# A change to a kernel

A Trainium2 kernel in Tile. Each change is traced through the code before it is run; then its result is given, and at the end why.

## The inputs

From the reference program:

~~~python
D_MODEL = 2048
BATCH = 1
SEQ = 256
DEPTH = 2
CHUNK = 64
Q_BLOCK = 128
HEAD_DIM = 128
N_HEADS = D_MODEL // HEAD_DIM
SB_HEADS = N_HEADS // 2
DIFF_HEADS = N_HEADS - SB_HEADS
SB_DIM = HEAD_DIM
DIFF_QK_DIM = HEAD_DIM // 2
DIFF_V_DIM = HEAD_DIM
ROT_DIM = DIFF_QK_DIM // 4
ROPE_THETA = 500000.0
SB_WIDTH = SB_HEADS * SB_DIM
DIFF_QK_WIDTH = DIFF_HEADS * 2 * DIFF_QK_DIM
DIFF_V_WIDTH = DIFF_HEADS * DIFF_V_DIM
MIX_WIDTH = SB_WIDTH + DIFF_V_WIDTH
IN_WIDTH = 3 * SB_WIDTH + 2 * DIFF_QK_WIDTH + DIFF_V_WIDTH
D_FF = (-(-8 * D_MODEL // 3) + 255) // 256 * 256
EPS = 1e-6
kernel_name = "stickbreak_diffattn_hybrid_encoder"
_drawn_inputs = setup_inputs
def setup_inputs(seed: int = 0) -> dict:
    key = jax.random.key(seed)
    ks = jax.random.split(key, 16)
    f32 = jnp.float32
    def nrm(k, shape, fan_in):
        return jax.random.normal(k, shape, f32) * (fan_in ** -0.5)
    def gain(k, shape):
        return 1.0 + 0.02 * jax.random.normal(k, shape, f32)
    return {
        "x": jax.random.normal(ks[0], (BATCH, SEQ, D_MODEL), f32),
        "w_in": nrm(ks[1], (DEPTH, D_MODEL, IN_WIDTH), D_MODEL),
        "w_o": nrm(ks[2], (DEPTH, MIX_WIDTH, D_MODEL), MIX_WIDTH),
        "sb_out_norm": gain(ks[3], (DEPTH, SB_HEADS, SB_DIM)),
        "diff_subln": gain(ks[4], (DEPTH, DIFF_HEADS, DIFF_V_DIM)),
        "lambda_q1": 0.1 * jax.random.normal(ks[5], (DEPTH, DIFF_QK_DIM), f32),
        "lambda_k1": 0.1 * jax.random.normal(ks[6], (DEPTH, DIFF_QK_DIM), f32),
        "lambda_q2": 0.1 * jax.random.normal(ks[7], (DEPTH, DIFF_QK_DIM), f32),
        "lambda_k2": 0.1 * jax.random.normal(ks[8], (DEPTH, DIFF_QK_DIM), f32),
        "pre_mix_norm": gain(ks[9], (DEPTH, D_MODEL)),
        "post_mix_norm": gain(ks[10], (DEPTH, D_MODEL)),
        "pre_ffn_norm": gain(ks[11], (DEPTH, D_MODEL)),
        "post_ffn_norm": gain(ks[12], (DEPTH, D_MODEL)),
        "w_gate": nrm(ks[13], (DEPTH, D_MODEL, D_FF), D_MODEL),
        "w_up": nrm(ks[14], (DEPTH, D_MODEL, D_FF), D_MODEL),
        "w_down": nrm(ks[15], (DEPTH, D_FF, D_MODEL), D_FF),
    }
def setup_inputs(seed=0):
    import zlib
    import numpy as np
    out = dict(_drawn_inputs(seed))
    spreads = {}
    factors = {'sb_out_norm': 3.381, 'diff_subln': 4.005, 'post_ffn_norm': 3.664}
    for name, (base, spread) in spreads.items():
        noise = np.random.default_rng([zlib.crc32(name.encode()), seed]).standard_normal(out[name].shape)
        drawn = base * np.exp(spread * noise) if base else spread * noise
        out[name] = __import__('jax').numpy.asarray(drawn.astype(out[name].dtype))
    for name, factor in factors.items():
        out[name] = (out[name] * factor).astype(out[name].dtype)
    return out
~~~

## The kernel

This version passes the check below. Parts that the changes do not touch are left out, as marked.

~~~python
import math
from contextlib import ExitStack, nullcontext
import concourse.bass as bass
import concourse.tile as tile
from concourse import mybir
from concourse._compat import with_exitstack
from concourse.masks import make_identity
F32 = mybir.dt.float32
F32R = mybir.dt.float32r
BF16 = mybir.dt.bfloat16
AF = mybir.ActivationFunctionType
ALU = mybir.AluOpType
AX = mybir.AxisListType
PSUM = bass.MemoryType.PSUM
P = 128
D = 2048
S = 256
L = 2
NT = S // P
KT = D // P
NH = 8
FF = 5632
CW = 512
EPS = 1e-6
NEG = -1e30
LOOKAHEAD = 4
PACE = 2
DEFER_ACT = 7
URGENT = 50
# ... lines 30 to 38 stand in the diff
FORMS_AT = {(2, 1): 2, (2, 3): 3}
SEVEN = (2, 4, 5, 6)
FIRST_SEVEN = (6,)
FIRST_ORDER = (0, 1, 3, 2, 7, 4, 6, 5)
NEXT_SEVEN = (5, 6)
MORE_SEVEN = (2, 3, 4, 5, 6)
HELPED_ONCE = (2, FF // CW - 1)
# ... lines 46 to 69 left out
def weight_order():
    order = []
    def queue(*blocks):
        order.append(blocks)
        return len(order) - 1
    def queue_pair(name, l, kp, c):
        return queue((name, l, 2 * kp, c), (name, l, 2 * kp + 1, c))
    roles = {}
    def queue_phase(key, name, l, kps, cc):
        for some in in_twos(kps):
            roles[queue(*((name, l, 2 * kp + 1, cc[1]) for kp in some))] = "u1", key, some
            for kp in some:
                roles[queue(*((name, l, 2 * kp, c) for c in cc))] = "first", key, (kp,)
        for some in in_twos(kps):
# ... lines 84 to 90 stand in the diff
            if n:
                queue_phase(("in", l, n), "w_in", l, IN_SEVENS[n], (ca, cb))
            for kp in IN_PLAIN[n]:
# ... lines 94 to 106 stand in the diff
                lay["up"][c, kp] = queue_pair("w_up", l, kp, c)
                if kp in gate_sevens(c):
                    sevens.add(lay["up"][c, kp])
        for half in range(2):
            cc = (2 * half, 2 * half + 1)
            order_d = [(c, kp) for kp in range(FF // P // 2) for c in cc]
            if half == 1 and l + 1 < L:
                order_d[-len(DOWN_LATE) :] = DOWN_LATE
            for c, kp in order_d:
                lay["down"][c, kp] = queue_pair("w_down", l, kp, c)
# ... lines 117 to 123 stand in the diff
    out = np.zeros((len(order), P, 2 * CW), np.float32)
    for i, (o, blocks) in enumerate(zip(out, order)):
        by_block = o.reshape(P, 2, CW).transpose(1, 0, 2)
        for j, (name, l, k, c) in enumerate(blocks):
            by_block[j] = inputs[name][l, k * P : (k + 1) * P, c * CW : (c + 1) * CW]
    return out
class Rooms:
    PASSING = ("a", "ah", "al", "w", "ra", "rb")
    SUMS = ("sh", "sl")
# ... lines 133 to 145 left out
    def tile(self, *args, **kw):
        for tags, pool in ((self.PASSING, self.passing), (self.SUMS, self.sums), (self.LATE, self.late)):
            if kw["tag"] in tags:
                return pool.tile(*args, **kw)
        return self.lasting.tile(*args, **kw)
# ... lines 151 to 169 left out
):
    nc = tc.nc
    const = ctx.enter_context(tc.tile_pool(name="const", bufs=1))
    small = ctx.enter_context(tc.tile_pool(name="small", bufs=4))
    wpool = ctx.enter_context(tc.tile_pool(name="wpool", bufs=1))
    ps = ctx.enter_context(tc.tile_pool(name="ps", bufs=1, space=PSUM))
    def acc_bank(name):
        return ps.tile([P, CW], F32, tag="acc", bufs=4, name=name)
    def bank(name):
        return ps.tile([P, CW], F32, tag="b", bufs=3, name=name)
    def last_bank(name):
        return ps.tile([P, CW], F32, tag="o", bufs=1, name=name)
# ... lines 182 to 188 stand in the diff
        for c in range(1, FF // CW):
            for n in (1, 2)[: 1 if c in HELPED_ONCE else 2]:
                helped[lay["gate"][c, gate_order(c)[n]]] = n == 1
    newest_seven = [None]
    jobs = []
    jobs_to = []
    for i in range(len(order)):
        role, _, kps = roles.get(i, (None, None, None))
        parts = 1 + len(kps[1]) if role == "last g1" else {"u1": 0, "first": 2}.get(role, 1)
        jobs += [(i, n) for n in range(parts)]
        jobs_to.append(len(jobs))
    ready = {}
    blocks, kept_u1 = {}, {}
    raws, loads = [], []
    fed = [0]
    def fetch(upto):
        while len(raws) < min(upto, len(stream)):
            i = len(raws)
            for j in range(i, min(i + EARLY + 1, mix_raw[3])):
                if j in sevens and j not in sums:
                    summed(j)
            if i in sevens:
                raws.append(sums[i])
                continue
            if i + 1 in sevens:
                g = mix_raw[0].tile([P, 2, CW], F32, tag="G", bufs=mix_raw[1], name=f"G{i}")
                with not_ahead(i):
                    loads.append(nc.sync.dma_start(g, stream[i]))
                raws.append(g)
                continue
            role, key, kps = roles.get(i, (None, None, None))
# ... lines 220 to 241 stand in the diff
    def summed(i):
        sums[i] = mix_raw[0].tile([P, 2, CW], F32, tag="T", bufs=mix_raw[2], name=f"T{i}")
        with not_ahead(i):
            loads.append(nc.sync.dma_start(sums[i], stream[i]))
        nc.gpsimd.dma_start(sums[i][:, 0, :], stream[i - 1][:, 0, :], accum_op=ALU.add)
    mix_pool = [None]
    mix_raw = [None, 0, 0, 0]
    def mixed_weights(i):
# ... lines 250 to 271 stand in the diff
        t2 = u[:, 1, :]
        nc.vector.tensor_tensor(out=t2, in0=t2, in1=u[:, 0, :], op=ALU.subtract)
        nc.vector.tensor_tensor(out=g, in0=g, in1=t2.unsqueeze(1).to_broadcast([P, 2, CW]), op=ALU.add)
        split(th2, tl2, t2)
        split(th[:, 0:2, :], tl[:, 0:2, :], g)
        t2 = th2, tl2
        return {"b22": b22, "t1": t1, "t2": t2, "t3": t3, "t4": t4}
    def split_tile(nm):
        hi = wpool.tile([P, 2, CW], F32R, tag="hi", bufs=6, name=f"hi{nm}")
        return hi, wpool.tile([P, 2, CW], F32R, tag="lo", bufs=6, name=f"lo{nm}")
    def rest_of(lo, src, hi):
        with behind():
            rests.append(nc.vector.tensor_tensor(out=lo, in0=src, in1=hi.bitcast(F32), op=ALU.subtract))
    def first_part(i, n, key, kp):
        raw, u1 = raws[i], kept_u1[key, kp]
        mine = blocks.setdefault((key, kp), {})
        hi, lo = split_tile(f"{i}_{n}")
        if n == 0:
            nc.vector.tensor_tensor(out=raw[:, 1, :], in0=raw[:, 0, :], in1=raw[:, 1, :], op=ALU.add)
            nc.scalar.activation(hi, raw, AF.Copy)
            nc.vector.tensor_tensor(out=u1[:, 1, :], in0=u1[:, 0, :], in1=raw[:, 1, :], op=ALU.subtract)
            rest_of(lo, raw, hi)
            names = "g0", "t1"
        else:
            nc.vector.tensor_tensor(out=raw[:, 1, :], in0=raw[:, 0, :], in1=u1[:, 1, :], op=ALU.add)
            for j, src in enumerate((u1[:, 1, :], raw[:, 1, :])):
# ... lines 298 to 300 left out
        for j, name in enumerate(names):
            mine[name] = hi[:, j, :], lo[:, j, :]
    def second_part(i, n, key, kps, every):
        raw = raws[i]
        hi, lo = split_tile(f"{i}_{n}")
        if n == 0:
            for j, kp in enumerate(kps):
                t2 = kept_u1[key, kp][:, 1, :]
                nc.vector.tensor_tensor(out=t2, in0=raw[:, j, :], in1=t2, op=ALU.add)
            src, hi, lo = (part[:, 0 : len(kps), :] for part in (raw, hi, lo))
            names = [(kp, "g1") for kp in kps]
        else:
            src = kept_u1[key, every[n - 1]]
# ... lines 314 to 316 left out
        for j, (kp, name) in enumerate(names):
            blocks[key, kp][name] = hi[:, j, :], lo[:, j, :]
    def feed(upto):
        fetch(upto)
        feed_jobs(jobs_to[min(upto, len(stream)) - 1])
    def feed_jobs(upto):
        while fed[0] < min(upto, len(jobs)):
            i, n = jobs[fed[0]]
            fetch(i + 1)
            raw = raws[i]
            fed[0] += 1
            if i in roles:
                role, key, kps = roles[i]
                if role == "first":
                    first_part(i, n, key, kps[0])
# ... lines 332 to 338 stand in the diff
            nc.scalar.activation(hi, raw, AF.Copy)
            ready[i] = (hi, lo)
            if i in helped:
                rest = nc.gpsimd.tensor_tensor(out=lo, in0=raw, in1=hi.bitcast(F32), op=ALU.subtract)
                if helped[i]:
                    tc.add_manual_dep(rest.ins, newest_seven[0].ins.name, AFTER, reason="the shared port")
                continue
            rest_of(lo, raw, hi)
    def rounded_next():
        i = jobs[fed[0]][0]
        fetch(i + 1)
        raw = raws[i]
        hi = wpool.tile([P, 2, CW], F32R, tag="hi", bufs=6, name=f"hi{i}")
        nc.scalar.activation(hi, raw, AF.Copy)
        lo = wpool.tile([P, 2, CW], F32R, tag="lo", bufs=6, name=f"lo{i}")
        ready[i] = (hi, lo)
        fed[0] += 1
        def rest(eng=nc.vector):
            r = eng.tensor_tensor(out=lo, in0=raw, in1=hi.bitcast(F32), op=ALU.subtract)
            if eng is nc.vector:
                rests.append(r)
# ... lines 360 to 362 left out
    held = [None, 0]
    follows, newest_rest = {}, {}
    def in_row(i):
        return tc.issue_after(follows[i].ins) if i in follows else nullcontext()
    def behind():
        if held[1] == 0:
            return nullcontext()
        held[1] -= 1
        return tc.issue_after(held[0].ins)
    def after_rests():
        return tc.issue_after(rests[-1].ins)
    def in_turn():
        return tc.issue_after(loads[-1].ins)
    def weights(i, ahead):
        feed_jobs(jobs_to[i] + ahead)
        return ready[i]
# ... lines 379 to 384 left out
    kept = ctx.enter_context(tc.tile_pool(name="kept", bufs=1, space=bass.MemoryType.DRAM))
# ... lines 386 to 392 left out
    def put_away(nm, n):
        if n == 0:
            away.append(kept.tile([P, NT, D], F32, name=f"away_{nm}"))
# ... lines 396 to 399 left out
    def late_room(shape, name, dtype=F32):
        return rooms.tile(shape, dtype, tag="late", name=name)
    def early_room(shape, name, dtype=F32):
        return rooms.tile(shape, dtype, tag="early", name=name)
# ... lines 404 to 410 left out
    idle = wpool.tile([P, CW], BF16, tag="lo", bufs=6, name="idle")
# ... lines 412 to 494 left out
    def rest_of_x(pb, t, cg, g0, tiles, js=range(4)):
# ... lines 496 to 506 left out
    def transposed(t, g0, tiles, cols=range(4)):
# ... lines 508 to 512 left out
        return [x_pool[0].tile([P, 2, S], F32R, tag="xT", bufs=KT, name=f"{nm}_{k}") for k in range(KT)]
    def squares_of(t, pool, nm, part, hs, behind=None):
# ... lines 515 to 520 left out
    def inv_rms(t, pool, nm, parts=None, part=None):
        ss = small.tile([P, 1], F32, tag="ssx", name=f"ssx_{nm}_{t}")
        if part is None:
            part = part_sums(t, nm)
# ... lines 525 to 536 left out
    def banks_for(n, ticks, held=False):
# ... lines 538 to 558 left out
    def unit(accs, stat, i, kp, toks, first, last, ahead=LOOKAHEAD):
        hi, lo = weights(i, ahead)
        for kk in range(2):
            tick()
            k = 2 * kp + kk
            for t in toks:
                st = stat[k]
                sh, sl = st[:, 0, t * P : (t + 1) * P], st[:, 1, t * P : (t + 1) * P]
                a = accs[t]
                nc.tensor.matmul(a, sh, hi[:, kk, :], start=first and kk == 0, stop=False, skip_group_check=open_sums[0])
                nc.tensor.matmul(a, sh, lo[:, kk, :], start=False, stop=False, skip_group_check=open_sums[0])
                nc.tensor.matmul(a, sl, hi[:, kk, :], start=False, stop=last and kk == 1, skip_group_check=open_sums[0])
    def squared(pool, src, ssm, c, t, nm):
        junk = pool.tile([P, CW], F32, tag="t2", name=f"jm_{nm}_{t}_{c}")
        nc.scalar.activation(junk, src, AF.Square, accum_out=ssm[t][:, c : c + 1])
    def gained(src, mg, gpost, c, t):
        nc.vector.tensor_tensor(out=mg[t, c // 2][:, c % 2, :], in0=src, in1=gpost[:, c * CW : (c + 1) * CW], op=ALU.mult)
    def shared_added(acc, mg, c, t):
        m = mg[t, c // 2][:, c % 2, :]
        nc.vector.tensor_tensor(out=m, in0=acc, in1=m, op=ALU.add)
        return m
    def evac_sum(pool, acc, mg, ssm, gpost, c, t, nm, summed=False):
# ... lines 581 to 583 left out
    def root_of(ssm, t, nm):
        tot = small.tile([P, 6], F32, tag="tot", name=f"tot_{nm}_{t}")
        three, most, half, ms, u, r = (tot[:, j : j + 1] for j in range(6))
# ... lines 587 to 597 left out
    def rescaled(mg, t, c, r):
        sl = x_part(t, c * CW, CW)
        nc.vector.scalar_tensor_tensor(out=sl, in0=mg[t, c // 2][:, c % 2, :], scalar=r, in1=sl, op0=ALU.mult, op1=ALU.add)
    def rescale(mg, ssm, t, nm, then=None, newest=None):
# ... lines 602 to 611 left out
        for c in range(4):
            if halves and c == 0:
                continue
            if halves and c == 3:
                for a in (0, CW // 2):
                    sl = x_part(t, c * CW + a, CW // 2)
# ... lines 618 to 631 left out
    def norm_pair(pool, ob, mix, mixed, h0, gcol, nm):
# ... lines 633 to 639 left out
        on = pool.tile([P, 4, P], F32, tag="t2", name=f"on_{nm}")
# ... lines 641 to 650 left out
        if nm[0] == "d":
            both = early_room([P, 2, 2, S], f"mix_{nm}", F32R)
        for j in range(2):
            mix[h0 + j] = both[:, j] if nm[0] == "d" else pool.tile([P, 2, S], F32R, tag="mixs", bufs=NH, name=f"mix_{nm}_{j}")
# ... lines 655 to 670 left out
    def attend(pool, kind, l, g, st, mix, mixed):
        for hp in range(2):
# ... lines 673 to 688 left out
            g0 = (64 if kind == "sb" else 80) + l * NH + h0
            yield from norm_pair(pool, ob, mix, mixed, h0 + (0 if kind == "sb" else NH), g0, nm)
    def stick_weights(pool, l, g, st):
        q, k = st["q"], st["k"]
        for hp in range(2):
# ... lines 694 to 720 left out
            ah = pool.tile([P, 2 * (S + P)], F32R, tag="ah", bufs=1, name=f"ah_{nm}")
            nc.scalar.activation(ah, a, AF.Copy)
            al = pool.tile([P, 2 * (S + P)], F32R, tag="al", bufs=1, name=f"al_{nm}")
# ... lines 724 to 818 left out
    def opening(pool, accs, xT, stats, sums_of, settle):
        xr = []
        def load():
            kp = len(xr)
            xr.append(pool.tile([P, 2, S], F32, tag="tok", name=f"xr{kp}"))
# ... lines 824 to 835 left out
        xr.append(pool.tile([P, 2, S], F32, tag="tok", name="xr0"))
# ... lines 837 to 839 left out
        both = []
        for i in range(2):
            both.append((
                wpool.tile([P, 2, CW], F32, tag="raw", bufs=4, name=f"raw{i}"),
                wpool.tile([P, 2, CW], F32R, tag="hi", bufs=6, name=f"hi{i}"),
                wpool.tile([P, 2, CW], F32R, tag="lo", bufs=6, name=f"lo{i}"),
# ... lines 846 to 861 left out
        for kp in range(KT // 2):
# ... lines 863 to 876 left out
    def first_stats(pool, rs):
        parts = []
        for t in range(NT):
            for h in range(0, 4, 2):
                both = early_room([P, 2, CW], f"x0_{t}_{h}")
# ... lines 882 to 893 left out
    def eight_in(accs, xT, l, cc, kp, toks, first, last, ahead=LOOKAHEAD):
# ... lines 895 to 902 left out
    def pair_forms(pool, spool, bufs, tiles, kp, nm, **kw):
        f = pool.tile([P, 2, S], F32, tag="t2", name=f"f{nm}_{kp}")
        for kk in range(2):
            st = tiles[2 * kp + kk]
            nc.vector.tensor_tensor(out=f[:, kk, :], in0=st[:, 0, :].bitcast(F32), in1=st[:, 1, :].bitcast(F32), op=ALU.add)
        return token_sums(pool, spool, bufs, f[:, 0, 0:P], f[:, 1, 0:P], f[:, 0, P:S], f[:, 1, P:S], f"{nm}_{kp}", **kw)
    def mixer_in(pool, l, rs, xT, mix, mixed, began):
        heads = {}
        forms, forms_o = {}, {}
        mix_pool[0] = pool.sums
        def sums_of(kp):
            forms[kp] = pair_forms(pool, pool.sums, len(IN_SEVENS[-1]), xT, kp, f"in{l}")
        for n, cc in enumerate(PAIRS):
            banks = began[0] if n == 0 and began else four_banks(n == 0, [f"in{l}_{c}_{t}" for t in range(NT) for c in cc])
            alone = n == len(PAIRS) - 1
            toks = {}
            def settle(t):
                with tc.high_priority(offset=URGENT):
                    for col, c in enumerate(cc):
# ... lines 922 to 924 left out
                        if kind in (2, 5):
                            if t == 0:
                                st["half"] = pool.tile([P, NT, CW], F32, tag="v", bufs=2, name=f"v{l}_{c}")
                            nc.scalar.activation(st["half"][:, t, :], src, AF.Copy, scale=rs[t][:, 0:1])
                            if t == 1:
                                st["v"] = st["half"]
                            continue
# ... lines 932 to 937 left out
            def flip(c, toks):
# ... lines 939 to 943 left out
                key = "q" if kind in (0, 3) else "k"
                tT = st[key] = pool.tile([P, 4, S], F32, tag="qk", bufs=4, name=f"{key}T{l}_{c}")
                for t in range(NT):
# ... lines 947 to 951 left out
                    nc.scalar.copy(tT[:, :, t * P : (t + 1) * P], pb.rearrange("p (h q) -> p h q", h=4))
                    yield 2
                st[key + "done"] = True
                if "qdone" in st and "kdone" in st:
                    if kind < 3:
                        start(stick_weights(pool, l, g, st))
                        start(attend(pool, "sb", l, g, st, mix, mixed))
                    else:
                        start(diff_weights(pool, l, g, st, ((range(4), 0),)))
                        start(diff_weights(pool, l, g, st, ((range(2), 1), (range(2, 4), 1))), 4)
                        start(attend(pool, "df", l, g, st, mix, mixed))
            if n == 0 and l == 0:
                opening(pool, banks, xT, first_stats(pool, rs), sums_of, settle)
# ... lines 965 to 971 stand in the diff
                    phased(banks, forms, xT, ("in", l, n), IN_SEVENS[n], [w[:, i, :] for i in range(3)])
                for j, kp in enumerate(kps):
                    last = j == len(kps) - 1
                    if n == 0 and 2 <= j < 4:
                        sums_of(j - 2)
                    if (n, j) in FORMS_AT:
                        sums_of(FORMS_AT[n, j])
                    if n == 0 and 3 <= j < 7:
                        put_away(f"in{l}", j - 3)
                    if n == 0 and j < 3:
                        continue
                    if n == 0 and j == 3:
                        for t in range(NT):
                            squares_of(t, pool, f"in{l}", began[1][t], (2, 3), began[2])
                        rs += [inv_rms(t, pool, f"in{l}", part=began[1][t]) for t in range(NT)]
                        scales(rs)
                    if last:
                        for t in range(NT):
                            eight_in(banks, xT, l, cc, kp, (t,), False, last)
                            settle(t)
                    else:
                        eight_in(banks, xT, l, cc, kp, range(NT), False, last)
                    if ahead and heads[0, 1].keys() >= {"qdone", "kdone"}:
                        kp = ahead.pop(0)
                        forms_o[kp] = pair_forms(pool, pool, 4, mix, kp, f"o{l}", tags=("tok", "tok"))
                for kp in ahead:
                    run_until(lambda: mixed >= {2 * kp, 2 * kp + 1})
                    forms_o[kp] = pair_forms(pool, pool, 4, mix, kp, f"o{l}", tags=("tok", "tok"))
# ... lines 1000 to 1005 left out
    def phased(banks, sums, tiles, key, kps, w):
        x11, x12, x21, x22 = banks
        job = next(n for n, (i, _) in enumerate(jobs) if roles.get(i, (0, 0))[:2] == ("first", key))
        def products(kp, *names):
            feed_jobs(job + 6 + next(n for n, left in enumerate(unread) if left))
            a11, a12, a22 = pair_blocks(tiles, kp)
            s1, s2, s3, s4 = sums[kp]
            todo = {
                "g0": (x11, a11), "t1": (x12, s1), "t2": (x22, s2), "t3": (x21, s3),
                "g1": (x11, a12), "b22": (x12, s4), "t4": (x21, a22),
            }
            for name in names:
# ... lines 1018 to 1021 left out
                product(bank, stat, blocks[key, kp][name], name not in begun, False)
                begun.add(name)
# ... lines 1024 to 1027 left out
        for kp in kps:
# ... lines 1029 to 1031 left out
        for some in in_twos(kps):
            tile_of.update({(kp, "g1"): len(unread) for kp in some})
            unread.append(len(some))
        for kp in kps:
            tile_of.update({(kp, name): len(unread) for name in ("b22", "t4")})
            unread.append(2)
        unread.append(1)
        def both(*names):
# ... lines 1040 to 1042 left out
        for two in in_twos(kps[:-2]):
            for names in (("g0", "t1"), ("t2", "t3")):
                for kp in two:
                    products(kp, *names)
        p1, p7, v1 = w
        both("g0")
        with tc.high_priority(offset=URGENT):
            nc.scalar.copy(p1, x11)
        both("t2")
        with tc.high_priority(offset=URGENT):
            nc.vector.tensor_tensor(out=v1, in0=x22, in1=p1, op=ALU.subtract)
        both("t3")
        with tc.high_priority(offset=URGENT):
            nc.scalar.copy(p7, x21)
            nc.vector.tensor_tensor(out=x21, in0=x21, in1=v1, op=ALU.subtract)
        both("t1")
        with tc.high_priority(offset=URGENT):
            nc.vector.tensor_tensor(out=x12, in0=x12, in1=v1, op=ALU.add)
            nc.vector.tensor_tensor(out=x22, in0=x12, in1=p7, op=ALU.subtract)
        for kp in kps:
# ... lines 1063 to 1067 left out
    def pair_blocks(tiles, kp):
        e, o = tiles[2 * kp], tiles[2 * kp + 1]
        return (e[:, 0, 0:P], e[:, 1, 0:P]), (o[:, 0, 0:P], o[:, 1, 0:P]), (o[:, 0, P:S], o[:, 1, P:S])
    def load_gain(pool, v, nm, gp=None):
        if gp is None:
            gp = pool.tile([P, D], F32, tag="gpost", bufs=1, name=f"gpost_{nm}")
# ... lines 1074 to 1077 left out
    def product(a, stat, moving, first, last):
        sh, sl = stat
        hi, lo = moving
        nc.tensor.matmul(a, sh, hi, start=first, stop=False, skip_group_check=open_sums[0])
        nc.tensor.matmul(a, sh, lo, start=False, stop=False, skip_group_check=open_sums[0])
        return nc.tensor.matmul(a, sl, hi, start=False, stop=last, skip_group_check=open_sums[0])
    def token_sums(pool, spool, bufs, a11, a12, a21, a22, nm, tags=("sh", "sl")):
        s = pool.tile([P, 4, P], F32, tag="t2", name=f"s{nm}")
        nc.vector.tensor_tensor(out=s[:, 0, :], in0=a21, in1=a22, op=ALU.add)
        nc.vector.tensor_tensor(out=s[:, 1, :], in0=s[:, 0, :], in1=a11, op=ALU.subtract)
        nc.vector.tensor_tensor(out=s[:, 2, :], in0=a21, in1=a11, op=ALU.subtract)
        nc.vector.tensor_tensor(out=s[:, 3, :], in0=a12, in1=s[:, 1, :], op=ALU.subtract)
        if spool is None:
# ... lines 1091 to 1098 stand in the diff
    def seven_products(banks, extra, sums, a11, a12, a22, hi, lo, m, first, last):
        s1, s2, s3, s4 = sums
        p1, p6, p7, q5 = extra
        todo = (
            (p1, a11, (hi[:, 0, :], lo[:, 0, :]), first, last),
            (banks[0], a12, (hi[:, 1, :], lo[:, 1, :]), False, False),
            (q5, s1, m["t1"], first, last),
            (banks[1], s4, m["b22"], False, False),
            (p6, s2, m["t2"], first, last),
            (p7, s3, m["t3"], first, last),
            (banks[2], a22, m["t4"], False, False),
        )
        for n, job in enumerate(todo):
            if n % 2 == 0:
                tick()
            newest_seven[0] = product(*job)
    def shared_part(extra, w):
        p1, p6, p7, q5 = extra
        nc.scalar.copy(w[0], p1)
        nc.vector.tensor_tensor(out=w[1], in0=p6, in1=w[0], op=ALU.subtract)
        nc.vector.tensor_tensor(out=w[2], in0=p7, in1=w[1], op=ALU.subtract)
        nc.vector.tensor_tensor(out=w[1], in0=q5, in1=w[1], op=ALU.add)
        return nc.vector.tensor_tensor(out=w[3], in0=q5, in1=w[2], op=ALU.subtract)
    def lo_last(banks, tiles, ws, kp, toks, first, last, kks=range(2)):
        for kk in kks:
            st = tiles[2 * kp + kk]
            for t in toks:
                tick()
                stat = (st[:, 0, t * P : (t + 1) * P], st[:, 1, t * P : (t + 1) * P])
                two = banks[2 * t : 2 * t + 2]
                for part, j, n in ((1, 0, 0), (0, 0, 1), (0, 1, 2)):
                    for a, w in zip(two, ws):
                        nc.tensor.matmul(a, stat[part], w[j][:, kk, :], start=first and kk + n == 0, stop=last and kk == 1 and n == 2)
    def passage(pool, accs, extra, mg, ssm, gpost, nm, g0, xT, idx, late_unit, names, eight):
        def last_units(t, some):
# ... lines 1134 to 1159 stand in the diff
            rests_next = [rounded_next()]
            gain(3, 0)
            r = [next(root)]
            rescaled(mg, 0, 0, r[0])
            last_units(1, (2,))
            pb = [turned_x(0, 0)]
            last_units(1, (3, 4, 5))
            rests_next.append(rounded_next())
            rests_next.pop(0)()
            rounded_x(pb[0], 0, 0, g0, xT)
            rests_next.pop(0)()
            rest_of_x(pb[0], 0, 0, g0, xT)
            rests_next.append(rounded_next())
            squared(pool, accs[2, 1], ssm, 2, 1, nm)
            rests_next.pop(0)()
            rests_next.append(rounded_next())
            rests_next.pop(0)()
            fetch(jobs[fed[0]][0] + 4)
            banks = four_banks(1, names)
            eight(banks, 0, (0,), True, False, range(2), 0)
            eight(banks, 1, (0,), False, False, (0,), 0)
            squared(pool, accs[3, 1], ssm, 3, 1, nm)
            root = root_of(ssm, 1, nm)
# ... lines 1183 to 1185 left out
            r.append(next(root))
            rescaled(mg, 1, 0, r[1])
            pb.append(turned_x(1, 0))
            eight(banks, 1, (0,), False, False, (1,), 0)
            gain(3, 1)
            rescaled(mg, 0, 1, r[0])
            rounded_x(pb[1], 1, 0, g0, xT)
            rest_of_x(pb[1], 1, 0, g0, xT)
            rests_next.append(rounded_next())
            eight(banks, 0, (1,), True, False, (0,), 0)
            pb.append(turned_x(0, 1))
            eight(banks, 0, (1,), True, False, (1,), 0)
            rounded_x(pb[2], 0, 1, g0, xT)
            rescaled(mg, 1, 1, r[1])
            rests_next.pop(0)()
            rests_next.append(rounded_next())
            rest_of_x(pb[2], 0, 1, g0, xT)
            pb.append(turned_x(1, 1))
            eight(banks, 1, (1,), False, False, range(2), 0)
            rests_next.pop(0)()
            turned_last = rounded_x(pb[3], 1, 1, g0, xT)
            newest = rest_of_x(pb[3], 1, 1, g0, xT)
        return r, banks, turned_last, newest
    began = None
    xT = None
    for l in range(L):
        pool = Rooms(tc, f"att{l}")
        if l == 0:
            xT = x_tiles("xT0")
        rs = []
        mix, mixed = {}, set()
        forms = mixer_in(pool, l, rs, xT, mix, mixed, began)
        nm = f"o{l}"
        mg = {}
# ... lines 1220 to 1229 stand in the diff
                forms[kp] = pair_forms(pool, pool.sums, len(IN_SEVENS[-1]), mix, kp, f"o{l}")
# ... lines 1231 to 1237 stand in the diff
                    for t, h in ((0, 0), (0, 1), (1, 0), (1, 1)):
                        load_x(t, h, away[-1] if l else None)
# ... lines 1240 to 1262 stand in the diff
        new_x_pool(f"xF{l}")
        xT = x_tiles(f"xF{l}")
        def late_unit(n, t):
            c, kp = late[n]
            unit({t: accs[c, t]}, mix, idx - 2 + n, kp, (t,), False, kp == LAST_O[-1], 0)
# ... lines 1268 to 1278 stand in the diff
            rounded_x(pb, t, cg, g0, xT)
            rest_of_x(pb, t, cg, g0, xT)
        third, fourth = gate_order(0)[2:4]
        eight(first_banks, 0, third, range(NT), False, False)
        part = [part_sums(t, f"ffn{l}") for t in range(NT)]
        for t in range(NT):
            squares_of(t, pool, f"ffn{l}", part[t], (0, 1), turned_last)
        for cg in (3, 2):
            for t in range(NT):
                with tc.issue_after(newest.ins):
                    rescaled(mg, t, cg, r[t])
                columns(turned_x(t, cg), t, cg)
        eight(first_banks, 0, fourth, range(NT), False, False, ahead=2)
# ... lines 1292 to 1295 left out
        mix_pool[0] = gu
        for tag, bufs, shape in (
            ("sh", len(SEVEN), [P, 4, P]),
            ("Th", 2, [P, 3, CW]),
            ("sl", len(SEVEN), [P, 4, P]),
            ("G", 3, [P, 2, CW]),
            ("T", 4, [P, 2, CW]),
        ):
            gu.tile(shape, F32, tag=tag, bufs=bufs, name=f"place_{tag}{l}")
        mix_raw[:] = gu, 3, 4, plan[l]["down"][0, 0]
        act = []
        forms = {}
        results = {}
        LAST = FF // CW - 1
        def act_room(c):
# ... lines 1311 to 1314 left out
            return late_room([P, 4, S], f"act{l}_{c}")
        def turned(c):
            for t in range(NT):
# ... lines 1318 to 1320 left out
                nc.scalar.copy(act[c][:, :, t * P : (t + 1) * P], pb.rearrange("p (k q) -> p k q", k=4))
            yield
        def pair_sums(kp):
            f = pool.tile([P, 2, S], F32, tag="t2", name=f"f{l}_{kp}")
            for kk in range(2):
                st = xT[2 * kp + kk]
                nc.vector.tensor_tensor(out=f[:, kk, :], in0=st[:, 0, :].bitcast(F32), in1=st[:, 1, :].bitcast(F32), op=ALU.add)
            forms[kp] = token_sums(pool, gu if kp in SEVEN else None, len(SEVEN), f[:, 0, 0:P], f[:, 1, 0:P], f[:, 0, P:S], f[:, 1, P:S], f"{l}_{kp}")
        def seven(banks, extra, c, kp, first, last):
            hi, lo = weights(plan[l]["gate"][c, kp], LOOKAHEAD)
            m = weights(plan[l]["up"][c, kp], LOOKAHEAD)
            e, o = xT[2 * kp], xT[2 * kp + 1]
            a11, a12, a22 = (e[:, 0, 0:P], e[:, 1, 0:P]), (o[:, 0, 0:P], o[:, 1, 0:P]), (o[:, 0, P:S], o[:, 1, P:S])
            seven_products(banks, extra, forms[kp], a11, a12, a22, hi, lo, m, first, last)
        for c in range(FF // CW):
            banks = four_banks(1 - c % 2, [f"c{q}_{l}_{c}" for q in ("11", "12", "21", "22")]) if c else first_banks
            mine = gate_sevens(c)
            order = gate_order(c)[0 if c else 4 :]
            extra = None
            for n, kp in enumerate(order, 0 if c else 2):
# ... lines 1341 to 1354 left out
                if kp == mine[0]:
                    extra = four_banks(c % 2, [f"{q}_{l}_{c}" for q in ("p1", "p6", "p7", "q5")])
# ... lines 1357 to 1387 left out
        mix_pool[0] = new_x_pool(f"sums{l}")
        dn = tc.alloc_tile_pool(name=f"dn{l}", bufs=4, reuse_waits="tile")
        mix_raw[:] = dn, 3, 3, plan[l]["down"][3, FF // P // 2 - 1] + 1
        exp_ln_tables()
        gpost = load_gain(dn, post_ffn_norm[l], f"ffn{l}")
        mg = {}
        ssm = [small.tile([P, 4], F32, tag="ssm", name=f"ssm_d{l}_{t}") for t in range(NT)]
        nkp = FF // P // 2
        for half in range(2):
            split, forms = {}, {}
# ... lines 1398 to 1411 left out
            got = four_banks(half, [f"dn{l}_{c}_{t}" for t in range(NT) for c in cc])
            accs = {(c, t): got[2 * t + c % 2] for c in cc for t in range(NT)}
            def down(kp, toks):
# ... lines 1415 to 1418 left out
                for kk in range(2):
# ... lines 1420 to 1422 left out
                    for t in toks:
                        sh, sl = jh[:, kk, t * P : (t + 1) * P], jl[:, kk, t * P : (t + 1) * P]
# ... lines 1425 to 1440 left out
            for kp in range(nkp - tail):
# ... lines 1442 to 1451 left out
                if kp == mine[0]:
                    extra = four_banks(1 - half, [f"{q}_d{l}_{half}" for q in ("p1", "p6", "p7", "q5")])
                down_seven(kp)
                if kp == mine[-1]:
                    for t in range(NT):
                        mg[t, half] = dn.tile([P, 2, CW], F32, tag="qk", bufs=4, name=f"mg_d{l}_{t}_{half}")
# ... lines 1458 to 1464 left out
            if half == 1:
                xT = None
            if by_hand:
                new_x_pool(f"x{l + 1}")
                xT = x_tiles(f"xI{l}")
                g0 = (l + 1) * KT
                def late_unit(n, t):
# ... lines 1472 to 1486 left out
                part = [part_sums(t, f"in{l + 1}") for t in range(NT)]
# ... lines 1488 to 1497 left out
            for t in range(NT):
# ... lines 1499 to 1502 left out
                for c in cc:
                    for kp in range(nkp - tail, nkp):
# ... lines 1505 to 1508 left out
                        for kk in range(2):
                            sh, sl = jh[:, kk, t * P : (t + 1) * P], jl[:, kk, t * P : (t + 1) * P]
# ... lines 1511 to 1526 left out
_OUTS = [((1, 256, 2048), "float32")]
# ... lines 1528 to 1538 left out
def kernel(**inputs):
# ... lines 1540 to 1549 left out
    for name, a in feeds:
        arrays[f"in_{name}_dram"] = a
        args.append(nc.dram_tensor(f"in_{name}_dram", a.shape, _mybir.dt.from_np(a.dtype), kind="ExternalInput").ap())
    for i, (shape, dtype) in enumerate(_OUTS):
        dt = _mybir.dt.from_np(_np.dtype(dtype))
        args.append(nc.dram_tensor(f"out_{i}_dram", shape, dt, kind="ExternalOutput").ap())
# ... lines 1556 to 1558 left out
    got = tuple(r.results[0][f"out_{i}_dram"] for i in range(len(_OUTS)))
    return got[0]
~~~

## The check

Each version is built for the chip and then run in the instruction-level simulator with its race detector on. The run must end, and the outputs must be finite and agree with the reference within bounds. A version can fail by a data race, a semaphore race, a deadlock, NaN or inf, wrong values, a read of memory that it has not written, or a refusal by the build. The simulator fills memory that was never written with NaN and refuses most reads of bytes that still belong to an earlier tile. Tile gives a tile its slot at its first write; tiles of one tag take their slots in the order in which the code first writes them, while other ready work may be reordered; a deadlock over slots is found when the kernel is built.

## Change 1, to the kernel above

~~~diff
--- before.py
+++ after.py
@@ -30,9 +30,9 @@
 TAIL = 3
 KP_O = (4, 5, 6, 7, 0, 2, 1, 3)
 O_PHASED, O_PLAIN = KP_O[:3], KP_O[3:]
-LATE_O = (6, 4, 0, 1, 5, 2)
+O_LATER = (4, 5, 6)
+LATE_O = (0, 1, 2)
 LAST_O = (3, 7)
-O_SEVEN = (4, 5)
 PAIRS = ((6, 8), (10, 7), (9, 0), (11, 2), (1, 3), (4, 5))
 IN_SEVENS = ((), (0, 1), (0, 1), (0, 1, 2, 3), (0, 1, 2), (0, 1, 2, 3))
 IN_PLAIN = tuple(tuple(kp for kp in range(8) if kp not in mine) for mine in IN_SEVENS)
@@ -84,7 +84,7 @@
             roles[queue(*((name, l, 2 * kp + 1, cc[0]) for kp in some))] = "g1", key, some
         roles[len(order) - 1] = "last g1", key, (some, kps)
     plan = []
-    sevens, own = set(), set()
+    sevens = set()
     for l in range(L):
         lay = {"in": {}, "o": {}, "gate": {}, "up": {}, "down": {}}
         for n, (ca, cb) in enumerate(PAIRS):
@@ -94,13 +94,12 @@
                 lay["in"][ca, kp] = queue_pair("w_in", l, kp, ca)
                 lay["in"][cb, kp] = queue_pair("w_in", l, kp, cb)
         queue_phase(("o", l), "w_o", l, O_PHASED, (0, 1))
-        order_o = [(c, kp) for kp in O_PLAIN for c in (0, 1)]
-        order_o += [(c, kp) for kp in LATE_O for c in (2, 3)] + [(c, kp) for c in (2, 3) for kp in LAST_O]
-        lay["order_o"] = order_o
-        for c, kp in order_o:
+        for kp in O_PLAIN:
+            for c in (0, 1):
+                lay["o"][c, kp] = queue_pair("w_o", l, kp, c)
+        queue_phase(("o2", l), "w_o", l, O_LATER, (2, 3))
+        for c, kp in [(c, kp) for kp in LATE_O for c in (2, 3)] + [(c, kp) for c in (2, 3) for kp in LAST_O]:
             lay["o"][c, kp] = queue_pair("w_o", l, kp, c)
-            if c == 3 and kp in O_SEVEN:
-                own.add(lay["o"][c, kp])
         for c in range(FF // CW):
             for kp in gate_order(c):
                 lay["gate"][c, kp] = queue_pair("w_gate", l, kp, c)
@@ -117,7 +116,7 @@
                 if c % 2 and kp in DOWN_SEVEN[half]:
                     sevens.add(lay["down"][c, kp])
         plan.append(lay)
-    return order, plan, sevens, own, roles
+    return order, plan, sevens, roles
 def weights_laid_out(inputs):
     import numpy as np
     order, *_ = weight_order()
@@ -182,7 +181,7 @@
     def four_banks(odd, names):
         makers = (bank, bank, bank, last_bank) if odd else (acc_bank,) * 4
         return [make(n) for make, n in zip(makers, names)]
-    order, plan, sevens, own, roles = weight_order()
+    order, plan, sevens, roles = weight_order()
     stream = [weights_in_turn[i].rearrange("p (k n) -> p k n", k=2) for i in range(len(order))]
     helped = {}
     for lay in plan:
@@ -220,22 +219,21 @@
             if role == "u1":
                 raws.append(None)
                 for j, kp in enumerate(kps):
-                    kept_u1[key, kp] = late_room([P, 2, CW], f"u1_{i}_{j}")
+                    kept_u1[key, kp] = upper_room(key, f"u1_{i}_{j}")
                     with not_ahead(i):
                         loads.append(nc.sync.dma_start(kept_u1[key, kp][:, 0, :], stream[i][:, j, :]))
                 continue
-            if i in own or i + 1 in own:
-                raw = mix_pool[0].tile([P, 2, CW], F32, tag="v", bufs=2, name=f"V{i}")
-            else:
-                raw = wpool.tile([P, 2, CW], F32, tag="raw", bufs=4, name=f"raw{i}")
-            mixing = bool({i, i + 1} & own)
+            raw = wpool.tile([P, 2, CW], F32, tag="raw", bufs=4, name=f"raw{i}")
             raws.append(raw)
             some = slice(0, {"g1": len, "last g1": lambda both: len(both[0])}.get(role, lambda _: 2)(kps))
-            with not_ahead(i) if mixing else nullcontext():
-                loads.append(nc.sync.dma_start(raw[:, some, :], stream[i][:, some, :]))
-            if not mixing:
-                usual.append((i, loads[-1]))
+            loads.append(nc.sync.dma_start(raw[:, some, :], stream[i][:, some, :]))
+            usual.append((i, loads[-1]))
     usual = []
+    def upper_room(key, name):
+        if key[0] != "o2":
+            return late_room([P, 2, CW], name)
+        return spare_rooms.pop(0) if spare_rooms else mix_pool[0].tile([P, 2, CW], F32, tag="v", bufs=2, name=name)
+    spare_rooms = []
     def not_ahead(i):
         return tc.issue_after(next(load.ins for j, load in reversed(usual) if j <= i - LEAD))
     sums = {}
@@ -250,22 +248,13 @@
         g, u = raws[i - 1], raws[i]
         hi = wpool.tile([P, 2, CW], F32R, tag="hi", bufs=6, name=f"hi{i}")
         lo = wpool.tile([P, 2, CW], F32R, tag="lo", bufs=6, name=f"lo{i}")
-        if i in own:
-            th = wpool.tile([P, 2, CW], F32R, tag="hi", bufs=6, name=f"Th{i}")
-            tl = wpool.tile([P, 2, CW], F32R, tag="lo", bufs=6, name=f"Tl{i}")
-            th2 = mix_pool[0].tile([P, 2 * (S + P)], F32R, tag="ah", bufs=1, name=f"T2h{i}")[:, 0:CW]
-            tl2 = mix_pool[0].tile([P, 2 * (S + P)], F32R, tag="al", bufs=1, name=f"T2l{i}")[:, 0:CW]
-        else:
-            th = mix_pool[0].tile([P, 3, CW], F32R, tag="Th", bufs=2, name=f"Th{i}")
-            tl = mix_pool[0].tile([P, 3, CW], F32R, tag="Tl", bufs=2, name=f"Tl{i}")
-            th2, tl2 = th[:, 2, :], tl[:, 2, :]
+        th = mix_pool[0].tile([P, 3, CW], F32R, tag="Th", bufs=2, name=f"Th{i}")
+        tl = mix_pool[0].tile([P, 3, CW], F32R, tag="Tl", bufs=2, name=f"Tl{i}")
+        th2, tl2 = th[:, 2, :], tl[:, 2, :]
         def split(h, l, w):
             nc.scalar.activation(h, w, AF.Copy)
             with in_row(i):
                 newest_rest[i] = nc.vector.tensor_tensor(out=l, in0=w, in1=h.bitcast(F32), op=ALU.subtract)
-        if i in own:
-            with after_rests():
-                nc.vector.tensor_tensor(out=u[:, 0, :], in0=g[:, 0, :], in1=u[:, 0, :], op=ALU.add)
         split(hi, lo, u)
         t1, b22 = ((hi[:, k, :], lo[:, k, :]) for k in range(2))
         t3, t4 = ((th[:, k, :], tl[:, k, :]) for k in range(2))
@@ -332,7 +321,7 @@
                 else:
                     second_part(i, n, key, *((kps, ()) if role == "g1" else kps))
                 continue
-            if i in sevens or i in own:
+            if i in sevens:
                 ready[i] = mixed_weights(i)
                 continue
             hi, lo = split_tile(i)
@@ -965,7 +954,7 @@
                 start(lambdas())
             else:
                 kps = IN_PLAIN[n]
-                ahead = list(O_SEVEN) if alone else []
+                ahead = list(O_PHASED[:2]) if alone else []
                 if n:
                     open_sums[0] = True
                     w = pool.tile([P, 4, CW], F32, tag="gpost", bufs=1, name=f"w{l}_{n}")
@@ -1091,8 +1080,9 @@
             both = late_room([P, 2, 4, P], f"ss{nm}", F32R)
             sh, sl = both[:, 0], both[:, 1]
         else:
-            sh = spool.tile([P, 4, P], F32R, tag=tags[0], bufs=bufs, name=f"sh{nm}")
-            sl = spool.tile([P, 4, P], F32R, tag=tags[1], bufs=bufs, name=f"sl{nm}")
+            shape = [P, 2 * (S + P)] if tags[0] == "ah" else [P, CW]
+            both = [spool.tile(shape, F32R, tag=tag, bufs=bufs, name=f"{h}{nm}") for tag, h in zip(tags, ("sh", "sl"))]
+            sh, sl = (part[:, 0:CW].rearrange("p (j c) -> p j c", j=4) for part in both)
         nc.scalar.activation(sh, s, AF.Copy)
         nc.vector.tensor_tensor(out=sl, in0=s, in1=sh.bitcast(F32), op=ALU.subtract)
         return [(sh[:, j, :], sl[:, j, :]) for j in range(4)]
@@ -1134,26 +1124,30 @@
             for n in some:
                 late_unit(n, t)
         def gain(c, t):
-            gained(mg[t, 1][:, c - 2, :] if t == 0 else accs[c, 1], mg, gpost, c, t)
+            gained(mg[t, 1][:, c - 2, :] if t == 0 and extra else accs[c, t], mg, gpost, c, t)
+        def whole(c):
+            return shared_added(accs[c, 0], mg, c, 0) if extra else accs[c, 0]
         m = [mg[t, 1][:, h, :] for t in range(NT) for h in range(2)]
-        p1, p6, p7, q5 = extra
+        p1, p6, p7, q5 = extra or [None] * 4
         by_hand = {mybir.EngineType.Activation, mybir.EngineType.DVE, mybir.EngineType.PE}
         with tc.manual_schedule(engines=by_hand):
             last_units(0, (0, 1))
-            nc.scalar.copy(m[0], p1)
-            nc.vector.tensor_tensor(out=m[1], in0=p6, in1=m[0], op=ALU.subtract)
-            nc.vector.tensor_tensor(out=m[2], in0=p7, in1=m[1], op=ALU.subtract)
+            if extra:
+                nc.scalar.copy(m[0], p1)
+                nc.vector.tensor_tensor(out=m[1], in0=p6, in1=m[0], op=ALU.subtract)
+                nc.vector.tensor_tensor(out=m[2], in0=p7, in1=m[1], op=ALU.subtract)
             feed(idx + 4)
-            nc.vector.tensor_tensor(out=m[1], in0=q5, in1=m[1], op=ALU.add)
-            nc.vector.tensor_tensor(out=m[3], in0=q5, in1=m[2], op=ALU.subtract)
-            for c in (2, 3):
-                nc.vector.tensor_tensor(out=accs[c, 1], in0=accs[c, 1], in1=m[c], op=ALU.add)
+            if extra:
+                nc.vector.tensor_tensor(out=m[1], in0=q5, in1=m[1], op=ALU.add)
+                nc.vector.tensor_tensor(out=m[3], in0=q5, in1=m[2], op=ALU.subtract)
+                for c in (2, 3):
+                    nc.vector.tensor_tensor(out=accs[c, 1], in0=accs[c, 1], in1=m[c], op=ALU.add)
             last_units(0, (2, 3))
-            squared(pool, shared_added(accs[2, 0], mg, 2, 0), ssm, 2, 0, nm)
+            squared(pool, whole(2), ssm, 2, 0, nm)
             gain(2, 0)
             last_units(0, (4, 5))
             last_units(1, (0, 1))
-            squared(pool, shared_added(accs[3, 0], mg, 3, 0), ssm, 3, 0, nm)
+            squared(pool, whole(3), ssm, 3, 0, nm)
             root = root_of(ssm, 0, nm)
             next(root)
             next(root)
@@ -1220,10 +1214,11 @@
         ssm = [small.tile([P, 4], F32, tag="ssm", name=f"ssm_o{l}_{t}") for t in range(NT)]
         got = four_banks(False, [f"o{l}_{c}_{t}" for t in range(NT) for c in (0, 1)])
         accs = {(c, t): got[2 * t + c] for c in (0, 1) for t in range(NT)}
-        for t in range(NT):
-            mg[t, 0] = pool.tile([P, 2, CW], F32, tag="qk", bufs=4, name=f"mg_o{l}_{t}_0")
+        for half in range(2):
+            for t in range(NT):
+                mg[t, half] = pool.tile([P, 2, CW], F32, tag="qk", bufs=4, name=f"mg_o{l}_{t}_{half}")
+        spare_rooms[:] = [mg[t, 1] for t in range(len(O_LATER) - 2)]
         w = [mg[0, 0][:, 0, :], mg[0, 0][:, 1, :], mg[1, 0][:, 0, :]]
-        units = plan[l]["order_o"]
         run_until(lambda: mixed >= {2 * kp + j for kp in O_PHASED for j in range(2)})
         for kp in O_PHASED:
             if kp not in forms:
@@ -1231,7 +1226,7 @@
         phased(got, forms, mix, ("o", l), O_PHASED, w)
         pool.end_of_sums()
         mix_pool[0] = pool
-        for n, (c, kp) in enumerate(units[: 2 * len(O_PLAIN)]):
+        for n, (c, kp) in enumerate([(c, kp) for kp in O_PLAIN for c in (0, 1)]):
             if n == 1:
                 xs[:] = [[late_room([P, D // 2], f"x{l}_{t}_{h}") for h in range(2)] for t in range(NT)]
                 with in_turn():
@@ -1240,23 +1235,20 @@
                 gpost = load_gain(pool, post_mix_norm[l], f"mix{l}")
             run_until(lambda: mixed >= {2 * kp, 2 * kp + 1})
             unit({t: accs[c, t] for t in range(NT)}, mix, plan[l]["o"][c, kp], kp, range(NT), False, kp == KP_O[-1])
+            if (c, kp) == (1, KP_O[-2]):
+                for later in O_LATER[2:]:
+                    forms[later] = pair_forms(pool, pool, 1, mix, later, f"later{l}", tags=("ah", "al"))
             if kp == KP_O[-1]:
                 for t in range(NT):
                     squared(pool, accs[c, t], ssm, c, t, nm)
                     gained(accs[c, t], mg, gpost, c, t)
         got = four_banks(True, [f"o{l}_{c}_{t}" for t in range(NT) for c in (2, 3)])
         accs = {(c, t): got[2 * t + c - 2] for c in (2, 3) for t in range(NT)}
+        w = [pool.tile([P, 2 * (S + P)], F32, tag="a", bufs=2, name=f"w{j}_o{l}")[:, 0:CW] for j in range(2)]
+        phased(got, forms, mix, ("o2", l), O_LATER, [w[0], w[1], w[0]])
         for kp in LATE_O[:-1]:
-            i, j = (plan[l]["o"][c, kp] for c in (2, 3))
-            if kp not in O_SEVEN:
-                for c, i in ((2, i), (3, j)):
-                    unit({t: accs[c, t] for t in range(NT)}, mix, i, kp, range(NT), kp == LATE_O[0], False)
-                continue
-            if kp == O_SEVEN[0]:
-                extra = four_banks(False, [f"{q}_o{l}" for q in ("p1", "p6", "p7", "q5")])
-            hi, lo = weights(i, LOOKAHEAD)
-            m = weights(j, LOOKAHEAD)
-            seven_products(got, extra, forms[kp], *pair_blocks(mix, kp), hi, lo, m, kp == O_SEVEN[0], kp == O_SEVEN[-1])
+            for c in (2, 3):
+                unit({t: accs[c, t] for t in range(NT)}, mix, plan[l]["o"][c, kp], kp, range(NT), False, False)
         g0 = 32 + l * KT
         idx = plan[l]["o"][2, LAST_O[0]]
         late = [(c, LATE_O[-1]) for c in (2, 3)] + [(c, kp) for c in (2, 3) for kp in LAST_O]
@@ -1268,11 +1260,9 @@
         def eight(banks, c, kp, toks, first, last, kks=range(2), ahead=LOOKAHEAD):
             ws = [weights(plan[l][name][c, kp], ahead) for name in ("gate", "up")]
             lo_last(banks, xT, ws, kp, toks, first, last, kks)
-        for t in range(NT):
-            mg[t, 1] = pool.tile([P, 2, CW], F32, tag="qk", bufs=4, name=f"mg_o{l}_{t}_1")
         names = [f"c{q}_{l}_0" for q in ("11", "12", "21", "22")]
         r, first_banks, turned_last, newest = passage(
-            pool, accs, extra, mg, ssm, gpost, nm, g0, xT, idx, late_unit, names,
+            pool, accs, None, mg, ssm, gpost, nm, g0, xT, idx, late_unit, names,
             lambda banks, n, *args: eight(banks, 0, gate_order(0)[n], *args),
         )
         def columns(pb, t, cg):
~~~

### Trace

1. The hunks in order.
 - Constants: `O_LATER = (4, 5, 6)`, `LATE_O = (0, 1, 2)`; `O_SEVEN` goes.
 - `weight_order`: `("o2", l)` phase for columns 2 and 3; `own` and `order_o` go.
 - `fetch`: `upper_room` places the o2 `u1` blocks in `mg[0, 1]` (tag "qk") or in "v".
 - `mixed_weights`: the `own` branches go.
 - `mixer_in`: `ahead` becomes `O_PHASED[:2]`.
 - `token_sums`: flat tiles, viewed as [P, 4, P]; tags "ah"/"al" allowed.
 - `passage`: `extra` may be None; `gain` and `whole` then read the PSUM banks.
 - Main loop: all four `mg` tiles made early, forms of block 6 remade, a second `phased` on the odd banks with scratch in tag "a".

2. Is every product of columns 2 and 3 counted once? The phase covers 4, 5, 6; the loop over `LATE_O[:-1]` covers 0, 1; `late` covers 2, 3, 7. That is all eight. The stream after the phase is (2,0),(3,0),(2,1),(3,1),(2,2),(3,2),(2,3),(2,7),(3,3),(3,7). `idx` is (2,3), so `idx - 2 + n` gives (2,2),(3,2),(2,3),(2,7),(3,3),(3,7), the order of `late`. The stop flag falls on kp 7. These indices agree.

3. Do the bank roles fit? `got` lists t outermost: t0c2, t0c3, t1c2, t1c3, which `phased` unpacks as x11, x12, x21, x22. The combination gives v1 = p6 - p1, x21 = p7 - v1, x12 = q5 + v1, x22 = x12 - p7. The removed code gave w3 = q5 - (p7 - (p6 - p1)) on the same operands after its later sum, the same value. Later units use `first=False`; the bits were set by the phase's matmuls, and the Trainium skill (PSUM) says Vector and Scalar writes do not change them, so the units accumulate onto the combined values.

4. Scratch is `[w[0], w[1], w[0]]`, so p1 and v1 are one tile. Does p1 get lost too early? Its only printed reader is `out=v1, in0=x22, in1=p1`, an elementwise update at one identical access pattern. Afterwards only v1 and p7 are read. p7 is in the other tile. Both are `[:, 0:CW]` F32 of a 768-element tile, so sizes hold. Each operation has at most one PSUM tensor input.

5. Who writes the forms for the second phase? Blocks 4 and 5 come from `ahead = list(O_PHASED[:2])` = [4, 5], in "tok" with bufs 4: two tiles per block, four slots, as `O_SEVEN` had. They are still live after `end_of_sums`. Block 6 was in `pool.sums`, which closes; `O_LATER[2:]` = (6,) is remade before use from mix 12 and 13, which `O_PHASED` already waited for. No read of the closed pool remains.

6. The remade forms take "ah" and "al", bufs 1, from after unit (1, 1) until the second phase. Could a head's own "ah" tile be traced later and wait on them for ever? Units left at that point are those of kp 3, heads 6 and 7. `attend` is a separate generator from `stick_weights`, and only the latter visibly makes "ah". Stick generators start once q and k are done: the g1 pair (1, 3) is the fifth, and the v pair (4, 5) comes last, so weights run ahead of attention through the whole last pair. The exact progress at this unit depends on left-out lines. The printed lines show no later "ah" writer, so this stays a residual risk only.

7. Where do the o2 `u1` blocks go, and when? Plain jobs number ten, 0 to 9 relative. `u1` has no job, so it is fetched with the first "first" job, number 10, fed when u + 5 >= 11, so u = 6, unit (0, 1). `spare_rooms` holds `mg[0, 1]` (`range(1)`); block 4 takes it and block 5 takes a "v" slot. Heads 0 to 3 are done then, since kp 0 ran and `run_until` asked for 2 and 3; the g0 v tile can be released. Block 6's `u1` precedes job 14, fed at u = 10 or in the phase, after heads 6 and 7 are done; the g1 slot serves it. `mix_pool[0]` was already set to `pool`, after `end_of_sums`.

8. Does `mg` on "qk" keep write order and capacity? Four tiles, bufs 4. `mg[0,0]` and `mg[1,0]` are first written in the first phase, then `mg[0,1]` by the load, `mg[1,1]` in the passage. `mg[0,1]` holds `u1` until the second phase's splits have read it; `gain(2, 0)` overwrites it afterwards, and Tile tracks that tile's hazards. Its unloaded half `[:, 1, :]` is written by `first_part` n = 0 before n = 1 reads it.

9. In `passage`, do the reads of accs hold banks too long? `four_banks(1, names)` reuses the odd slots. The last readers of `accs[2, 0]` and `accs[3, 0]` are now `gain(2, 0)` and `gain(3, 0)`. Both stand before `eight(banks, 0, (0,), ...)`, so the by-hand PE order waits on earlier work. Token 1 keeps `accs[c, 1]` as source, unchanged. Scalar and Vector reads of one bank are serialized by Tile.

10. `newest_seven[0]` was formerly set in the o section. Is it still set before a helped job asks for `.ins`? First helped use is gate order[1] of c = 1. With `FIRST_ORDER` ending 6, 5 and `FIRST_SEVEN = (6,)`, call gate(0,6) job j; its own two `weights` calls feed to j + 5. The helped job is j + 6, fed at kp 5, after `seven_products` set the name. It closes by one job.

11. `token_sums` view: [P, CW] and the 768-wide slice both become [P, 4, P], matching `s`; outputs are F32R written by Scalar and Vector, legal stationary operands. The "sh" size is 2048 bytes as before. The `own` loads' `not_ahead` goes with those loads; the o2 `u1` loads keep it.

12. The riskiest new access is the "ah"/"al" reuse for block 6, closed on the printed lines by stick weights running before the v columns. The next is `mg[0, 1]` as `u1`, closed by Tile's ordering before `gain(2, 0)`. No step reached a failure; the forecast is a pass, with a slot deadlock the main alternative.

Verdict before the run: it passes the check (chance of passing: 75 in 100).

### Result

The version passed the check. It also gave the right result on a Trainium2 chip.

## Why change 1 passed

A near version deadlocked:

~~~text
DeadlockException: Deadlock detected!
Tile u1_117_0_3503 (needed by I-3504, InstDMACopy from kernel.py::224) is waiting for a slot of tag 'v' of pool 'att0_lasting' (bufs=2); all of that tag's slots are held by u1_114_0_3379, u1_114_1_3381.
Tile raw122_3601 (needed by I-3602, InstDMACopy from kernel.py::229) is waiting for a slot of tag 'raw' of pool 'wpool' (bufs=4); all of that tag's slots are held by raw118_3505, raw119_3526, raw120_3540, raw121_3589.
If the tiles on a line above must be live at the same time, raise bufs= for their tag or give some of them another tag.
  line 1550, in kernel: with _tile.TileContext(nc) as tc:
~~~

From that version to this one:

~~~diff
--- before.py
+++ after.py
@@ -233,8 +233,6 @@
         if key[0] != "o2":
             return late_room([P, 2, CW], name)
-        tag, bufs = ("v", 2) if uppers[0] < 2 else ("qk", 4)
-        uppers[0] += 1
-        return mix_pool[0].tile([P, 2, CW], F32, tag=tag, bufs=bufs, name=name)
-    uppers = [0]
+        return spare_rooms.pop(0) if spare_rooms else mix_pool[0].tile([P, 2, CW], F32, tag="v", bufs=2, name=name)
+    spare_rooms = []
     def not_ahead(i):
         return tc.issue_after(next(load.ins for j, load in reversed(usual) if j <= i - LEAD))
@@ -1217,6 +1215,8 @@
         got = four_banks(False, [f"o{l}_{c}_{t}" for t in range(NT) for c in (0, 1)])
         accs = {(c, t): got[2 * t + c] for c in (0, 1) for t in range(NT)}
-        for t in range(NT):
-            mg[t, 0] = pool.tile([P, 2, CW], F32, tag="qk", bufs=4, name=f"mg_o{l}_{t}_0")
+        for half in range(2):
+            for t in range(NT):
+                mg[t, half] = pool.tile([P, 2, CW], F32, tag="qk", bufs=4, name=f"mg_o{l}_{t}_{half}")
+        spare_rooms[:] = [mg[t, 1] for t in range(len(O_LATER) - 2)]
         w = [mg[0, 0][:, 0, :], mg[0, 0][:, 1, :], mg[1, 0][:, 0, :]]
         run_until(lambda: mixed >= {2 * kp + j for kp in O_PHASED for j in range(2)})
@@ -1246,7 +1246,5 @@
         accs = {(c, t): got[2 * t + c - 2] for c in (2, 3) for t in range(NT)}
         w = [pool.tile([P, 2 * (S + P)], F32, tag="a", bufs=2, name=f"w{j}_o{l}")[:, 0:CW] for j in range(2)]
-        w.append(pool.tile([P, 2 * (S + P)], F32, tag="w", bufs=3, name=f"w2_o{l}")[:, 0:CW])
-        uppers[0] = 0
-        phased(got, forms, mix, ("o2", l), O_LATER, w)
+        phased(got, forms, mix, ("o2", l), O_LATER, [w[0], w[1], w[0]])
         for kp in LATE_O[:-1]:
             for c in (2, 3):
@@ -1263,6 +1261,4 @@
             ws = [weights(plan[l][name][c, kp], ahead) for name in ("gate", "up")]
             lo_last(banks, xT, ws, kp, toks, first, last, kks)
-        for t in range(NT):
-            mg[t, 1] = pool.tile([P, 2, CW], F32, tag="qk", bufs=4, name=f"mg_o{l}_{t}_1")
         names = [f"c{q}_{l}_0" for q in ("11", "12", "21", "22")]
         r, first_banks, turned_last, newest = passage(
~~~

The tightest place is the room for the three upper blocks of the second phase. All three must live together. `second_part` splits each `kept_u1` only in the "last g1" jobs, and the jobs run in order, so block 6's "first" jobs come earlier and need its own u1.

The passing version gives three homes: `spare_rooms.pop(0)` hands block 4 `mg[0, 1]` (`range(1)`), and blocks 5 and 6 take the two "v" slots.

The near version counted in `uppers[0]`. Blocks 4 and 5 (`u1_114_0`, `u1_114_1`) took both "v" slots while the plain units ran. Then `uppers[0] = 0` stood just before `phased`, and block 6's u1 is fetched only inside that phase, so the count sent it to "v" again instead of "qk". The message says exactly that: `u1_117` waits for "v", held by the two `u1_114` tiles. `raw122` waits behind it, because `raw118` to `raw121` cannot be used up.

The deciding rule, that a tag has only its bufs slots and a held one is not given again, comes from the message and the code. The near version gave no program, so nothing of it reached a chip.

The trace in hindsight. The step that decided it is 7, which places block 4 in `mg[0, 1]` and blocks 5 and 6 in "v". It leaves out why all three live at once: "last g1" reads the first two after block 6's jobs.

Step 7 is false in "fed at u = 10 or in the phase": the ten plain units run 0 to 9, and u = 9 feeds only through job 13, so job 14 is fed in the phase.

Step 12 ranked "ah"/"al" as the riskiest access; the near version broke over "v". Its "closed on the printed lines by stick weights running before the v columns" is false: step 6 itself leaves the point to lines not printed, and the weights of the fifth pair (1, 3) run through the last pair, which is the v pair (4, 5).

Step 6 left its doubt to lines not printed. The pass settles that no slot cycle arises over "ah"/"al". Step 10 also leans on the unprinted part of the gate loop.

To carry over. When a change keeps several blocks live through a phase, count the slots of each tag against the blocks live together. If a counter or list picks the tag, check on which side of a reset each look-ahead fetch falls.
